# A change to a kernel

A Trainium2 kernel in Tile for eight cores. Each change is traced through the code before it is run; then its result is given, and at the end why.

## The inputs

From the reference program:

~~~python
D_MODEL = 2048
BATCH = 1
SEQ = 256
DEPTH = 2
N_MIXERS = 2
N_A_LAYERS = (DEPTH + 1) // 2
N_B_LAYERS = DEPTH // 2
DA_HEAD_DIM = 128
DA_HEADS = D_MODEL // (2 * DA_HEAD_DIM)
SW_HEAD_DIM = 64
SW_HEADS = D_MODEL // SW_HEAD_DIM
SW_KV_HEADS = SW_HEADS // 8
SW_GROUP = SW_HEADS // SW_KV_HEADS
SW_QKV_WIDTH = (SW_HEADS + 2 * SW_KV_HEADS) * SW_HEAD_DIM
WINDOW = 128
Q_BLOCK = 128
D_FF = 4 * D_MODEL
ROPE_THETA = 10000.0
LN_EPS = 1e-5
ALPHA = (2 * DEPTH) ** 0.25
BETA = (8 * DEPTH) ** -0.25
N_MOD = 6
kernel_name = "hybrid_diffattn_swa_sink_deepnorm_adaln"
_drawn_inputs = setup_float32
def setup_float32(seed: int = 0) -> dict:
    key = jax.random.key(0)
    ks = jax.random.split(key, 24)
    f32 = jnp.float32
    def nrm(k, shape, s):
        return jax.random.normal(k, shape, f32) * s
    D = D_MODEL
    return {
        "x": nrm(ks[0], (BATCH, SEQ, D), 1.0),
        "c": nrm(ks[1], (BATCH, D), 1.0),
        "w_ada": nrm(ks[2], (DEPTH, D, N_MOD * D), 0.2 * D ** -0.5),
        "b_ada": nrm(ks[3], (DEPTH, N_MOD * D), 0.02),
        "ln_mix_g": 1.0 + nrm(ks[4], (DEPTH, D), 0.02),
        "ln_mix_b": nrm(ks[5], (DEPTH, D), 0.02),
        "ln_mlp_g": 1.0 + nrm(ks[6], (DEPTH, D), 0.02),
        "ln_mlp_b": nrm(ks[7], (DEPTH, D), 0.02),
        "w_up": nrm(ks[8], (DEPTH, D, D_FF), D ** -0.5),
        "w_down": nrm(ks[9], (DEPTH, D_FF, D), BETA * D_FF ** -0.5),
        "a_w_qkv": nrm(ks[10], (N_A_LAYERS, D, 3 * D), D ** -0.5),
        "a_w_o": nrm(ks[11], (N_A_LAYERS, D, D), BETA * D ** -0.5),
        "a_lambda_q1": nrm(ks[12], (N_A_LAYERS, DA_HEAD_DIM), 0.1),
        "a_lambda_k1": nrm(ks[13], (N_A_LAYERS, DA_HEAD_DIM), 0.1),
        "a_lambda_q2": nrm(ks[14], (N_A_LAYERS, DA_HEAD_DIM), 0.1),
        "a_lambda_k2": nrm(ks[15], (N_A_LAYERS, DA_HEAD_DIM), 0.1),
        "a_subln_g": 1.0 + nrm(ks[16], (N_A_LAYERS, 2 * DA_HEAD_DIM), 0.02),
        "b_w_qkv": nrm(ks[17], (N_B_LAYERS, D, SW_QKV_WIDTH), D ** -0.5),
        "b_b_qkv": nrm(ks[18], (N_B_LAYERS, SW_QKV_WIDTH), 0.02),
        "b_sinks": nrm(ks[19], (N_B_LAYERS, SW_HEADS), 0.5),
        "b_w_o": nrm(ks[20], (N_B_LAYERS, D, D), BETA * D ** -0.5),
        "b_b_o": nrm(ks[21], (N_B_LAYERS, D), 0.02),
    }
def setup_float32(seed=0):
    import zlib
    import numpy as np
    out = dict(_drawn_inputs(seed))
    spreads = {}
    factors = {'a_lambda_q2': 3.091,
     'a_lambda_k2': 3.1,
     'a_subln_g': 22.42,
     'b_b_qkv': 7.227,
     'b_sinks': 8.0,
     'b_b_o': 3.819}
    for name, (base, spread) in spreads.items():
        noise = np.random.default_rng([zlib.crc32(name.encode()), seed]).standard_normal(out[name].shape)
        drawn = base * np.exp(spread * noise) if base else spread * noise
        out[name] = __import__('jax').numpy.asarray(drawn.astype(out[name].dtype))
    for name, factor in factors.items():
        out[name] = (out[name] * factor).astype(out[name].dtype)
    return out
def setup_inputs():
    return {k: jnp.asarray(v).astype(jnp.bfloat16) for k, v in setup_float32(0).items()}
~~~

## The kernel

This version passes the check below. Parts that the changes do not touch are left out, as marked.

~~~python
import math
import numpy as np
import ml_dtypes
from concourse import mybir, bass
F32 = mybir.dt.float32
BF = mybir.dt.bfloat16
ALU = mybir.AluOpType
ACT = mybir.ActivationFunctionType
AX = mybir.AxisListType.X
EPS = 1e-5
ALPHA = 4.0 ** 0.25
D = 2048
NEG = -1e30
GROUPS = [list(range(8))]
E8 = ("core_a", "core_b", "hbm")
def input_shard_spec():
    col3 = (None, None, E8)
    return {
        "w_up": col3,
        "w_down": (None, E8, None),
        "a_w_o": col3,
        "b_w_o": col3,
        "ln_mix_g": (None, E8),
        "ln_mix_b": (None, E8),
        "b_b_o": (None, E8),
        "b_sinks": (None, E8),
    }
def _tables():
    t = np.arange(256, dtype=np.float64)
    def rope(dim):
        inv = 1.0 / (10000.0 ** (np.arange(0, dim, 2, dtype=np.float64) / dim))
        ang = inv[:, None] * t[None, :]
        c, s = np.cos(ang), np.sin(ang)
        return np.concatenate([c, c], 0), np.concatenate([-s, s], 0)
    ca, sa = rope(128)
    cb, sb = rope(64)
    cb, sb = np.tile(cb, (2, 1)), np.tile(sb, (2, 1))
    i = np.arange(128)
    ident = np.eye(128)
    perm_a = np.zeros((128, 128))
    perm_a[(i + 64) % 128, i] = 1
    perm_b = np.zeros((128, 128))
    perm_b[(i // 64) * 64 + (i % 64 + 32) % 64, i] = 1
    dup = np.zeros((128, 128))
    dup[i % 64, i] = 1
    duprot = np.zeros((128, 128))
    duprot[(i % 64 + 32) % 64, i] = 1
    q, k = i[:, None], i[None, :]
    causal = np.where(k <= q, 0.0, NEG)
    prev = np.where(k > q, 0.0, NEG)
    grp = (i[:, None] // 8 == i[None, :] // 8) / D
    sel = np.zeros((128, 128))
    sel[:8] = i[None, :] % 8 == np.arange(8)[:, None]
    return np.concatenate(
        [ident, perm_a, prev, causal, ca, sa, perm_b, dup, duprot, cb / 8, sb / 8, grp, sel], 1
    ).astype(ml_dtypes.bfloat16)
def kernel(tc, ins, outs):
    nc = tc.nc
    x_in = ins["x"]
    out = outs[0]
    table = nc.inline_tensor(_tables())
    NA, NB = 1024, 1920
    NSEM = 40
    SYNC = mybir.DependencyInfo(mybir.DependencyClass.Sync, mybir.DependencyReason.DATA)
    sp = nc.sync.partition_id()
    ap_ = nc.scalar.partition_id()
    with (
        tc.sbuf_pool(name="w", bufs=13) as wp,
        tc.sbuf_pool(name="c", bufs=1) as cp,
        tc.sbuf_pool(name="t", bufs=2) as tp,
        tc.sbuf_pool(name="z", bufs=3) as zp,
        tc.sbuf_pool(name="res", bufs=3) as rp,
        tc.sbuf_pool(name="pay", bufs=1) as payp,
        tc.psum_pool(name="mm", bufs=4) as pm,
        tc.psum_pool(name="ax", bufs=2) as px,
        tc.psum_pool(name="sc", bufs=2) as psc,
        tc.manual_schedule(engines={mybir.EngineType.PE, mybir.EngineType.Pool, mybir.EngineType.DVE, mybir.EngineType.Activation, mybir.EngineType.SP}),
    ):
        crow = cp.tile([16, 128], BF, name="crow")
        nc.scalar.dma_start(out=crow[:], in_=ins["c"][0].rearrange("(k p) -> k p", p=128))
        cst = cp.tile([128, NB], BF, name="cst")
        csu = cp.tile([128, 256], BF, name="csu")
        nc.scalar.dma_start(out=cst[:, 0:128], in_=table[:, 0:128])
        rowa = cp.tile([12, 256], BF, name="rowa")
        nc.scalar.dma_start(out=rowa[:], in_=ins["b_ada"][:, :].rearrange("l (s n) -> (l s) n", s=6)[:, bass.ds(ap_ * 256, 256)])
        nc.scalar.preload_act_table(ACT.Silu)
        xo = cp.tile([128, 2, 256], BF, name="xo")
        nc.sync.dma_start(out=xo[:], in_=x_in[0][:, bass.ds(sp * 256, 256)].rearrange("(h p) d -> p h d", p=128))
        rowb = cp.tile([8, 256], BF, name="rowb")
        rowc = cp.tile([6, 256], BF, name="rowc")
        nc.vector.memset(rowc[:], 0.0)
        row8 = cp.tile([8, 2, 256], BF, name="row8")
        sink = cp.tile([128, 4], BF, name="sink")
        bq = ins["b_b_qkv"][0]
        def small_loads_b():
            for n, nm in enumerate(("a_lambda_q1", "a_lambda_k1", "a_lambda_q2", "a_lambda_k2")):
                nc.gpsimd.dma_start(out=rowb[n // 2:1 + n // 2, 128 * (n % 2):128 * (n % 2) + 128], in_=ins[nm][:, :])
            nc.gpsimd.dma_start(out=rowb[2:3, :], in_=ins["a_subln_g"][:, :])
            for n, nm in enumerate(("ln_mix_g", "ln_mix_b")):
                nc.gpsimd.dma_start(out=rowb[3 + 2 * n:5 + 2 * n, :], in_=ins[nm][:, :])
            nc.gpsimd.dma_start(out=rowb[7:8, :], in_=ins["b_b_o"][:, :])
        def small_loads_c():
            gp = nc.gpsimd.partition_id()
            for n, nm in enumerate(("ln_mlp_g", "ln_mlp_b")):
                nc.gpsimd.dma_start(out=rowc[2 * n:2 + 2 * n, :], in_=ins[nm][:, bass.ds(gp * 256, 256)])
                nc.gpsimd.dma_start(out=row8[:, n, :], in_=ins[nm][1].rearrange("(c n) -> c n", c=8))
            nc.gpsimd.dma_start(out=rowc[4:5, :], in_=bq[bass.ds(gp * 256, 256)].unsqueeze(0))
            nc.gpsimd.dma_start(out=rowc[5:6, 0:64], in_=bq[bass.ds((gp // 2) * 64 + 2048, 64)].unsqueeze(0))
            nc.gpsimd.dma_start(out=rowc[5:6, 64:128], in_=bq[bass.ds((gp // 2) * 64 + 2304, 64)].unsqueeze(0))
            nc.gpsimd.dma_start(out=sink[:], in_=ins["b_sinks"][0].partition_broadcast(128))
        queue = []
        WINDOW = 4
        units = {}
        def throttled(i):
            if len(queue) >= WINDOW:
                tc.add_manual_dep(i.ins, queue[-WINDOW].ins.name, SYNC, reason="throttle")
            queue.append(i)
        W = {}
        def load(srcs, shape, key):
            t = wp.tile([128, 4096], BF, name="wt", tag="w")
            v = t[:].rearrange("p (a b) -> p a b", b=shape)
            part = 1024 // shape
            for a0 in range(4):
                for n, (s, c0, c1) in enumerate(srcs):
                    sl = slice(a0 * part, a0 * part + part)
                    i = nc.sync.dma_start(out=v[:, sl, c0:c1], in_=s[:, sl, :])
                    throttled(i)
                    if n == 0:
                        units[key + (a0,)] = i
            W[key] = v
        def kview(w):
            return w.rearrange("(k p) n -> p k n", p=128)
        def load_ada(l, s):
            v = kview(ins["w_ada"][l])
            load([(v[:, :, bass.ds(sp * 256 + 2048 * s, 256)], 0, 256)], 256, ("ada", l, s))
        load_ada(0, 1)
        load_ada(0, 0)
        aq = kview(ins["a_w_qkv"][0])
        load([(aq[:, :, bass.ds(sp * 256, 256)], 0, 256)], 256, ("qkv0", 0))
        def load_mlp_up(l, tiles=range(4)):
            v = kview(ins["w_up"][l])
            for n in tiles:
                load([(v[:, :, 256 * n:256 * n + 256], 0, 256)], 256, ("up", l, n))
        def load_mlp_down(l):
            v = kview(ins["w_down"][l])
            for n in range(4):
                load([(v[:, :, 512 * n:512 * n + 512], 0, 512)], 512, ("dn", l, n))
        def load_rest():
            load([(aq[:, :, bass.ds(sp * 256 + 2048, 256)], 0, 256)], 256, ("qkv0", 1))
            throttled(nc.sync.dma_start(out=cst[:, 128:NA], in_=table[:, 128:NA]))
            load([(aq[:, :, bass.ds(sp * 256 + 4096, 256)], 0, 256)], 256, ("qkv0", 2))
            load([(kview(ins["a_w_o"][0]), 0, 256)], 256, ("wo", 0))
            load_ada(0, 2)
            load_ada(0, 4)
            load_ada(0, 3)
            load_mlp_up(0)
            load_mlp_down(0)
            throttled(nc.sync.dma_start(out=cst[:, NA:], in_=table[:, NA:NB]))
            load_ada(0, 5)
            load_ada(1, 1)
            load_ada(1, 0)
            bqv = kview(ins["b_w_qkv"][0])
            load([(bqv[:, :, bass.ds((sp // 2) * 64 + 2048, 64)], 0, 64),
                  (bqv[:, :, bass.ds((sp // 2) * 64 + 2304, 64)], 64, 128)], 256, ("kv1",))
            load([(bqv[:, :, bass.ds(sp * 256, 256)], 0, 256)], 256, ("q1",))
            load_ada(1, 2)
            load([(kview(ins["b_w_o"][0]), 0, 256)], 256, ("wo", 1))
            load_ada(1, 4)
            load_mlp_up(1, (0, 1))
            load_ada(1, 3)
            throttled(nc.sync.dma_start(out=csu[:], in_=table[:, NB:NB + 256]))
            load_mlp_up(1, (2, 3))
            load_ada(1, 5)
            load_mlp_down(1)
        ident = cst[:, 0:128]
        perm_a = cst[:, 128:256]
        wmask = cst[:, 256:512]
        causal = cst[:, 384:512]
        tCA, tSA = cst[:, 512:768], cst[:, 768:1024]
        perm_b = cst[:, 1024:1152]
        dup = cst[:, 1152:1280]
        duprot = cst[:, 1280:1408]
        tCB, tSB = cst[:, 1408:1664], cst[:, 1664:1920]
        warm = cp.tile([128, 4], F32, name="warm")
        nc.vector.memset(warm[:], 0.0)
        ones = cp.tile([128, 128], BF, name="ones")
        nc.vector.memset(ones[:], 1.0)
        onesd = cp.tile([128, 2], BF, name="onesd")
        nc.vector.memset(onesd[:], 1.0 / D)
        epst = cp.tile([128, 1], F32, name="epst")
        nc.vector.memset(epst[:], EPS)
        pc = px.tile([128, 1024], BF, name="pc", tag="ax")
        nc.tensor.transpose(pc[:, 0:16], crow[:], ident[0:16, 0:16])
        cact = cp.tile([128, 16], BF, name="cact")
        nc.scalar.activation(cact[:], pc[:, 0:16], ACT.Silu)
        nc.scalar.preload_act_table_set("natural_log_exp_and_others")
        xT = cp.tile([128, 2, 2, 128], BF, name="xT")
        p = pm.tile([128, 2, 2, 128], BF, name="ptx", tag="mm")
        for h in range(2):
            for j in range(2):
                nc.tensor.transpose(p[:, h, j, :], xo[:, h, j * 128:j * 128 + 128], ident)
        nc.vector.tensor_copy(xT[:], p[:])
        pt = px.tile([128, 1024], BF, name="pt", tag="ax")
        for j in range(2):
            nc.tensor.transpose(pt[:, 12 * j:12 * j + 12], rowa[:, 128 * j:128 * j + 128], ident[0:12, 0:12])
        cola = cp.tile([128, 2, 12], F32, name="cola")
        nc.vector.tensor_copy(cola[:].rearrange("p a b -> p (a b)"), pt[:, 0:24])
        def ada_b(l, s):
            return cola[:, :, 6 * l + s]
        mod = {}
        def ada(l, s):
            ada_mm(l, s)()
        def ada_mm(l, s, pool=None):
            w = W["ada", l, s]
            p = pool.tile([128, 512], F32, name="pada", tag="mm") if pool else px.tile([128, 512], F32, name="pada", tag="ax")
            for j in range(2):
                for k in range(16):
                    nc.tensor.matmul(p[:, j:j + 1], w[:, k, 128 * j:128 * j + 128], cact[:, k:k + 1], start=(k == 0), stop=(k == 15))
            def finish():
                m = cp.tile([128, 2], F32, name=f"mod{l}{s}")
                if s in (1, 2, 4, 5):
                    nc.vector.scalar_tensor_tensor(m[:], p[:, 0:2], 1.0, ada_b(l, s), ALU.add, ALU.add)
                else:
                    nc.vector.tensor_tensor(m[:], p[:, 0:2], ada_b(l, s), ALU.add)
                mod[l, s] = m
            return finish
        HOLDS = [
            (("qkv0", 1, 0), ("h", 0, 1)),
            (("up", 0, 0, 0), ("o", 0, 0)),
            (("up", 0, 1, 0), ("o", 0, 1)),
            (("up", 0, 1, 1), ("u", 0, 0)),
            (("up", 0, 2, 1), ("u", 0, 1)),
            (("ada", 1, 0, 2), ("r", 0, 0)),
            (("kv1", 3), ("v", 0, 0)),
            (("up", 1, 0, 0), ("o", 1, 0)),
            (("ada", 1, 3, 0), ("u", 1, 0)),
        ]
        def dest(shape, name, dt=BF):
            return cp.tile(shape, dt, name=name)
        shared = {}
        distinct = []
        for h in range(2):
            bo = dest([128, 8, 256], f"bo{h}")
            wd = 264 if h == 0 else 260
            bu = dest([128, 8, 264], f"bu{h}")
            br = dest([128, 8, 64], f"br{h}")
            shared["h", 0, h] = bu[:, :, 0:256]
            shared["res", 1, h] = br[:]
            for l in range(2):
                shared["o", l, h] = shared["r", l, h] = bo[:]
                shared["f", 1, h, l] = bu[64 * l:64 * l + 64, :, 0:256]
                shared["r", 2, h, l] = bo[:, :, 128 * l:128 * l + 128]
                shared["u", l, h] = shared["v", l, h] = bu[:, :, 0:wd]
                shared["su", l, h] = shared["sv", l, h] = bu[:, :, wd - 4:wd]
            shared["u", 1, h] = bu[:]
            shared["su", 1, h] = bu[:, :, 260:264]
            distinct += [bo, bu, br]
        xwarm = dest([128, 8, 4], "xwarm", F32)
        xgate = dest([128, 8, 2], "xgate", F32)
        shared["warm"], shared["gate"] = xwarm[:], xgate[:]
        distinct += [xwarm, xgate]
        with tc.collective(replica_groups=GROUPS, shared_outs=[t[:] for t in distinct], sems=NSEM) as cc:
            sems = list(cc.sems)
            def send(key, src, **kw):
                d = shared[key]
                s = sems.pop()
                cc.remote_dma_broadcast_einops(d, src, remote_sem=s, **kw)
                cc.wait_inc(s, 16, acquire=[d])
            AG = dict(repeat="R p f -> S p R f")
            A2A = dict(rearrange="R p S f -> S p R f")
            send("warm", warm[:], **AG)
            small_loads_b()
            ev = {}
            ada(0, 1)
            ada(0, 0)
            for h in range(2):
                pay = payp.tile([128, 264], BF, name="payh", tag=f"pay{h}")
                for j in range(2):
                    ev["h", 0, h] = nc.vector.tensor_scalar(pay[:, 128 * j:128 * j + 128], xT[:, h, j, :], mod[0, 1][:, j:j + 1], mod[0, 0][:, j:j + 1], ALU.mult, ALU.add)
                send(("h", 0, h), pay[:, 0:256], **AG)
            load_rest()
            small_loads_c()
            def columns(rows, n, name):
                pt = px.tile([128, 1024], BF, name="pt" + name, tag="ax")
                for j in range(2):
                    nc.tensor.transpose(pt[:, n * j:n * j + n], rows[:, 128 * j:128 * j + 128], ident[0:n, 0:n])
                c = cp.tile([128, 2, n], F32, name="col" + name)
                nc.vector.tensor_copy(c[:].rearrange("p a b -> p (a b)"), pt[:, 0:2 * n])
                return c
            colb = columns(rowb, 8, "b")
            mix_g, mix_b = [[colb[:, :, 3 + 2 * n + l] for l in range(2)] for n in range(2)]
            bo_col = colb[:, :, 7]
            lam_init = 0.8 - 0.6 * math.exp(-0.3 * 0)
            lpf = cp.tile([128, 2], F32, name="lpf")
            onesf = cp.tile([128, 128], F32, name="onesf")
            nc.vector.memset(onesf[:], 1.0)
            nc.vector.tensor_tensor(lpf[:], colb[:, 0, 0:2], colb[:, 1, 0:2], ALU.mult)
            pl = px.tile([128, 512], F32, name="pl", tag="ax")
            nc.tensor.matmul(pl[:, 0:2], onesf[:], lpf[:], start=True, stop=True)
            lex = cp.tile([128, 2], F32, name="lex")
            nc.scalar.activation(lex[:], pl[:, 0:2], ACT.Exp)
            nlam = cp.tile([128, 1], F32, name="nlam")
            nc.vector.tensor_scalar(nlam[:], lex[:, 1:2], lex[:, 0:1], lam_init, ALU.subtract, ALU.subtract)
            gsub = cp.tile([128, 2], F32, name="gsub")
            nc.vector.tensor_scalar(gsub[:], colb[:, :, 2], 1.0 - lam_init, None, ALU.mult)
            res = {}
            qk, vtok, q1, v1, z, st, hid, ab_up = {}, {}, {}, {}, {}, {}, {}, {}
            k0 = cp.tile([128, 2, 256], BF, name="k0")
            scale_a = 128 ** -0.5
            rot0 = {}
            def qkv0(h):
                d = shared["h", 0, h]
                for m in range(2):
                    qs = tp.tile([128, 2, 128], BF, name="qs", tag="qs", bufs=4)
                    p = pm.tile([128, 2, 128], F32, name="pqk", tag="mm")
                    for n in range(2):
                        for k in range(16):
                            nc.tensor.matmul(p[:, n, :], W["qkv0", m][:, k, 128 * n:128 * n + 128], d[:, k // 2, (k % 2) * 128:(k % 2) * 128 + 128], start=(k == 0), stop=(k == 15))
                    nc.scalar.activation(qs[:], p[:], ACT.Copy, scale=scale_a if m == 0 else 1.0)
                    rot0[h, m] = qs
                    yield
                pv = pm.tile([128, 512], F32, name="pv", tag="mm")
                for k in range(16):
                    nc.tensor.matmul(pv[:, 0:256], d[:, k // 2, (k % 2) * 128:(k % 2) * 128 + 128], W["qkv0", 2][:, k, :], start=(k == 0), stop=(k == 15))
                vt = cp.tile([128, 256], BF, name=f"vt{h}")
                nc.scalar.copy(vt[:], pv[:, 0:256])
                vtok[h] = vt
                yield
            def rope0(h, m):
                hs = slice(h * 128, h * 128 + 128)
                qs = rot0[h, m]
                pr = pm.tile([128, 2, 128], F32, name="prot", tag="mm")
                nc.tensor.matmul(pr[:], perm_a, qs[:], start=True, stop=True)
                t1 = tp.tile([128, 2, 128], BF, name="t1", tag=f"t1{m}")
                t2 = tp.tile([128, 2, 128], BF, name="t2", tag=f"t2{m}")
                nc.vector.tensor_tensor(t1[:], qs[:], tCA[:, hs].unsqueeze(1).to_broadcast([128, 2, 128]), ALU.mult)
                nc.vector.tensor_tensor(t2[:], pr[:], tSA[:, hs].unsqueeze(1).to_broadcast([128, 2, 128]), ALU.mult)
                if m == 0:
                    qk[h] = (t1, t2)
                else:
                    nc.vector.tensor_tensor(k0[:, :, hs], t1[:], t2[:], ALU.add)
            def attn0(h):
                nk = h + 1
                ks = slice(0, 128 * nk)
                s = psc.tile([128, 2, 256], F32, name="s", tag="s")
                for c in range(2):
                    for n in range(2):
                        nc.tensor.matmul(s[:, c, ks], qk[h][n][:, c, :], k0[:, c, ks], start=(n == 0), stop=False)
                    nc.tensor.matmul(s[:, c, h * 128:h * 128 + 128], ident, causal, start=False, stop=True)
                mx = tp.tile([128, 2], F32, name="mx")
                nc.vector.tensor_reduce(mx[:], s[:, 0:2, ks], AX, ALU.max, negate=True)
                e = tp.tile([128, 2, 256], BF, name="e", tag="e")
                sm = tp.tile([128, 2], F32, name="sm")
                for c in range(2):
                    nc.scalar.activation(e[:, c, ks], s[:, c, ks], ACT.Exp, bias=mx[:, c:c + 1], accum_out=sm[:, c:c + 1])
                yield
                rc = tp.tile([128, 3], F32, name="rc")
                nc.vector.reciprocal(rc[:, 0:2], sm[:])
                nc.vector.tensor_scalar(rc[:, 2:3], rc[:, 1:2], nlam[:], None, ALU.mult)
                a = tp.tile([128, 256], BF, name="a")
                nc.vector.tensor_scalar(a[:, ks], e[:, 0, ks], rc[:, 0:1], None, ALU.mult)
                nc.vector.scalar_tensor_tensor(a[:, ks], e[:, 1, ks], rc[:, 2:3], a[:, ks], ALU.mult, ALU.add)
                pt_ = px.tile([128, 1024], BF, name="pat", tag="ax")
                for b in range(nk):
                    nc.tensor.transpose(pt_[:, b * 128:b * 128 + 128], a[:, b * 128:b * 128 + 128], ident)
                aT = tp.tile([128, 256], BF, name="aT")
                nc.vector.tensor_copy(aT[:, ks], pt_[:, ks])
                yield
                po = pm.tile([128, 512], F32, name="po", tag="mm")
                for b in range(nk):
                    nc.tensor.matmul(po[:, 0:256], aT[:, b * 128:b * 128 + 128], vtok[b][:], start=(b == 0), stop=(b == nk - 1))
                sq = tp.tile([128, 256], BF, name="sq")
                rs = tp.tile([128, 1], F32, name="rs")
# ... lines 374 to 376 left out
                on = tp.tile([128, 256], BF, name="on")
                nc.scalar.activation(on[:], po[:, 0:256], ACT.Copy, scale=rs[:])
                yield
                pt_ = px.tile([128, 1024], BF, name="pot", tag="ax")
                o = tp.tile([128, 2, 128], BF, name="o")
                for j in range(2):
                    nc.tensor.transpose(pt_[:, j * 128:j * 128 + 128], on[:, j * 128:j * 128 + 128], ident)
                for j in range(2):
                    ev["o", 0, h] = nc.vector.tensor_scalar(o[:, j, :], pt_[:, j * 128:j * 128 + 128], gsub[:, j:j + 1], None, ALU.mult)
                send(("o", 0, h), o[:].rearrange("p a b -> p (a b)"), **AG)
                yield
            spare = []
            def heat0(n):
                p = px.tile([128, 512], F32, name="heat", tag="ax")
                for _ in range(n):
                    nc.tensor.matmul(p[:], ident, cst[:, 512:1024], start=True, stop=True)
            def heat(n):
                if not spare:
                    spare.append(psc.tile([128, 2, 256], F32, name="s", tag="s"))
                for _ in range(n):
                    nc.tensor.matmul(spare[0][:].rearrange("p a b -> p (a b)"), ident, cst[:, 512:1024], start=True, stop=True)
            k1 = cp.tile([128, 2, 256], BF, name="k1")
            nc.gpsimd.memset(k1[:], 0.0)
            ck = cp.tile([128, 256], BF, name="ck")
            sk = cp.tile([128, 256], BF, name="sk")
            ab_q = cp.tile([128, 3, 2], F32, name="abq")
            def tables1():
                for t, src in ((ck, tCB), (sk, tSB)):
                    nc.vector.tensor_scalar(t[:], src, 8.0, None, ALU.mult)
            def qkv1(h):
# ... lines 407 to 410 left out
                def project(n):
                    p = pm.tile([128, 130], F32, name="pq1", tag="mm")
                    w = W["q1",] if n < 2 else W["kv1",]
                    c0 = 128 * n if n < 2 else 0
                    for k in range(16):
                        nc.tensor.matmul(p[:, 0:wd], w[:, k, c0:c0 + 128], d[:, k // 2, k % 2, 0:wd], start=(k == 0), stop=(k == 15))
                    return p
                def centre(n, p):
                    if h == 0:
                        nc.vector.tensor_tensor(ab_q[:, n, :], p[:, 128:130], abq_bias[:, n, :], ALU.add)
                    t = tp.tile([128, 128], F32, name=f"tq{n}", tag=("tup", "rup", "tq")[n])
                    nc.vector.scalar_tensor_tensor(t[:], st["v", 0, h][:, 0:128], ab_q[:, n, 0:1], p[:, 0:128], ALU.mult, ALU.subtract)
                    return t
                def normalize(n, t):
                    nc.vector.tensor_tensor(t[:], t[:], st["v", 0, h][:, 128:256], ALU.mult)
                    qs = tp.tile([128, 128], BF, name=f"qs1{n}")
                    nc.scalar.activation(qs[:], t[:], ACT.Identity, bias=ab_q[:, n, 1:2], scale=-1.0)
                    return qs
                def rope_q(n, qs):
                    pr = px.tile([128, 128], F32, name="prq", tag="ax")
                    nc.tensor.matmul(pr[:], perm_b, qs[:], start=True, stop=True)
                    t1 = tp.tile([128, 128], BF, name="t11", tag=f"t1{n}")
                    t2 = tp.tile([128, 128], BF, name="t21", tag=f"t2{n}")
                    nc.vector.tensor_tensor(t1[:], qs[:], tCB[:, hs], ALU.mult)
                    nc.vector.tensor_tensor(t2[:], pr[:], tSB[:, hs], ALU.mult)
                    q1[h][n] = (t1, t2)
                def rope_k(kv):
                    pr = px.tile([128, 2, 128], F32, name="prk", tag="ax")
                    nc.tensor.matmul(pr[:, 0, :], dup, kv[:], start=True, stop=True)
                    nc.tensor.matmul(pr[:, 1, :], duprot, kv[:], start=True, stop=True)
                    t3 = tp.tile([128, 128], BF, name="t31")
                    t4 = tp.tile([128, 128], BF, name="t41")
                    nc.vector.tensor_tensor(t3[:], pr[:, 0, :], ck[:, hs], ALU.mult)
                    nc.vector.tensor_tensor(t4[:], pr[:, 1, :], sk[:, hs], ALU.mult)
                    return t3, t4
                def add_k(t3, t4):
                    for n in range(2):
                        rows = slice(64 * n, 64 * n + 64)
                        nc.vector.tensor_tensor(k1[rows, n, hs], t3[rows], t4[rows], ALU.add)
# ... lines 450 to 481 left out
                pvt = px.tile([128, 1024], BF, name="pvt", tag="ax")
                nc.tensor.transpose(pvt[:, 0:128], kv[:], ident)
                yield
                v1[h] = cp.tile([128, 64], BF, name=f"vd{h}")
                nc.scalar.copy(v1[h][:], pvt[:, 64:128])
                yield
            def attn1(h):
# ... lines 489 to 491 left out
                def scores(m):
                    s = spare.pop() if spare else psc.tile([128, 2, 256], F32, name="s", tag="s")
                    nm = tp.tile([128, 2], F32, name=f"nm{m}")
                    e = tp.tile([128, 2, 256], BF, name=f"e1{m}", tag=f"e{m}")
                    sm = tp.tile([128, 2], F32, name=f"sm{m}")
                    es = tp.tile([128, 2], F32, name=f"es{m}")
# ... lines 498 to 509 left out
                def scaled_probs(m):
                    e, sm, es = pairs[m]
                    nc.vector.tensor_tensor(sm[:], sm[:], es[:], ALU.add)
                    nc.vector.reciprocal(sm[:], sm[:])
                    nc.vector.tensor_scalar(e[:, 0, ks], e[:, 0, ks], sm[:, 0:1], None, ALU.mult)
                    if m == 0 or h == 1:
                        nc.vector.tensor_scalar(e[:, 1, ks], e[:, 1, ks], sm[:, 1:2], None, ALU.mult)
                    else:
                        nc.scalar.activation(e[:, 1, ks], e[:, 1, ks], ACT.Copy, scale=sm[:, 1:2])
                def transposed(m):
                    e, sm, es = pairs[m]
                    pt_ = px.tile([128, 2, 2, 128], BF, name="pat1", tag="ax")
                    for n in range(2):
                        for b in range(nk):
                            nc.tensor.transpose(pt_[:, b, n, :], e[:, n, b * 128:b * 128 + 128], ident)
                    pTs[m] = tp.tile([128, 2, 2, 128], BF, name=f"pT{m}")
                    nc.scalar.copy(pTs[m][:, 0:nk], pt_[:, 0:nk])
# ... lines 527 to 544 left out
                o = tp.tile([128, 2, 128], BF, name="o")
                for m in range(2):
                    if h:
                        po = psc.tile([128, 2, 256], F32, name="s", tag="s")[:, 0, 0:128]
                    else:
                        po = pm.tile([128, 128], F32, name="po1", tag="mm")[:]
# ... lines 551 to 553 left out
                    ev["o", 1, h] = nc.scalar.copy(o[:, m, :], po)
                send(("o", 1, h), o[:].rearrange("p a b -> p (a b)"), **AG)
                yield
            def small(shape, name):
                return cp.tile(shape, F32, name=name)
            aff = {}
            def affine(kind, l, g, b, gate, ml, s_sc, s_sh):
                ab = cp.tile([128, 2, 2], BF, name=f"ab{kind}{l}")
                nc.vector.tensor_tensor(ab[:, :, 0], g, mod[ml, s_sc][:], ALU.mult)
                af = small([128, 2], f"af{kind}{l}")
                nc.vector.tensor_copy(af[:], ab[:, :, 0])
                aff[kind, l] = (ab, af, gate)
                def shift():
                    t = small([128, 2], f"abt{kind}{l}")
                    nc.vector.tensor_tensor(t[:], b, mod[ml, s_sc][:], ALU.mult)
                    nc.vector.tensor_tensor(ab[:, :, 1], t[:], mod[ml, s_sh][:], ALU.add)
                if (ml, s_sh) in mod:
                    shift()
                return shift
            def push(kind, l, h, y):
                ab, af, gate = aff[kind, l]
                late = (kind, l) == ("u", 1)
                wd = 130 if h == 0 or late else 128
                whole = payp.tile([128, 264], BF, name="pay", tag=f"pay{h}")[:, 0:2 * wd + 4]
                pay = whole[:, 0:2 * wd].rearrange("p (a b) -> p a b", a=2)
                zt = zp.tile([128, 2, 128], BF, name="z")
                zz = tp.tile([128, 2, 128], BF, name="zz")
                for j in range(2):
                    nc.vector.scalar_tensor_tensor(zt[:, j, :], y[:, j, 0:128], gate[:, j:j + 1], res[kind, l, h][:, j, :], ALU.mult, ALU.add)
                nc.scalar.activation(zz[:], zt[:], ACT.Square)
                for j in range(2):
# ... lines 585 to 591 left out
                ps = px.tile([128, 512], F32, name="pst", tag="ax")
# ... lines 593 to 597 left out
                ev[kind, l, h] = nc.vector.tensor_tensor(whole[:, 2 * wd + 2:2 * wd + 4], ps[:, 0:2], hi, ALU.subtract)
                send((kind, l, h), whole, **AG)
                yield
            def rstd_of(mean, name):
                nv = tp.tile([128, 1], F32, name="nv" + name)
                nc.vector.tensor_scalar(nv[:], mean[:, 0:1], mean[:, 0:1], mean[:, 1:2], ALU.mult, ALU.subtract)
                rs = tp.tile([128, 1], F32, name="rs" + name)
                nc.scalar.activation(rs[:], nv[:], ACT.Ln, bias=epst[:], scale=-1.0)
                nc.scalar.activation(rs[:], rs[:], ACT.Exp, scale=-0.5)
                return rs
            def stats(kind, l, h):
                d = shared["s" + kind, l, h]
                ss = tp.tile([128, 2], F32, name="ss")
                nc.vector.tensor_reduce(ss[:], d.rearrange("p r (a f) -> p f r a", a=2), mybir.AxisListType.XY, ALU.add)
                rs = rstd_of(ss, "t")
                dg = tp.tile([128, 3, 128], BF, name="dg")
                nc.vector.tensor_scalar(dg[:, 0, :], ident, ss[:, 0:1], None, ALU.mult)
                yield
                nc.vector.tensor_scalar(dg[:, 1, :], ident, rs[:], None, ALU.mult)
                nc.vector.scalar_tensor_tensor(dg[:, 2, :], ident, rs[:], dg[:, 1, :], ALU.mult, ALU.subtract)
                yield
                ps = px.tile([128, 512], F32, name="pst2", tag="ax")
                nc.tensor.matmul(ps[:, 0:256], ones[:], dg[:, 0:2, :], start=True, stop=False)
                nc.tensor.matmul(ps[:, 128:256], ones[:], dg[:, 2, :], start=False, stop=True)
                t = zp.tile([128, 256], F32, name="st")
                nc.scalar.copy(t[:], ps[:, 0:256])
                st[kind, l, h] = t
                yield
            def residual(kind, l, h, nkey, ga, ba):
                s_ = st[kind, l, h]
                t = tp.tile([128, 2, 128], F32, name="rt", tag="rt")
                r = rp.tile([128, 2, 128], F32, name="res", tag="res")
                nc.vector.tensor_tensor(t[:], z[kind, l, h][:], s_[:, 0:128].unsqueeze(1).to_broadcast([128, 2, 128]), ALU.subtract)
                nc.vector.tensor_tensor(t[:], t[:], s_[:, 128:256].unsqueeze(1).to_broadcast([128, 2, 128]), ALU.mult)
                for j in range(2):
                    nc.scalar.activation(r[:, j, :], t[:, j, :], ACT.Identity, bias=ba[:, j:j + 1], scale=ga[:, j:j + 1])
                res[nkey + (h,)] = r
            def scaled(tag, src, m, add=None):
                r = small([128, 2], f"scl{tag}")
                if add is None:
                    nc.vector.tensor_scalar(r[:], src, m, None, ALU.mult)
                else:
                    nc.vector.scalar_tensor_tensor(r[:], src, m, add, ALU.mult, ALU.add)
                return r
            def wo(l, h):
                d = shared["o", l, h].rearrange("p r (j t) -> p r j t", j=2)
                p = pm.tile([128, 2, 256], F32, name="pwo", tag="mm")
                for j in range(2):
                    for k in range(16):
                        nc.tensor.matmul(p[:, j, 0:128], W["wo", l][:, k, j * 128:j * 128 + 128], d[:, k // 2, k % 2, :], start=(k == 0), stop=(k == 15))
                    yield
                yield from push("u", l, h, p)
            held = {}
            def up(l, h, lag=1):
                late = l == 1
                wd = 130 if h == 0 or late else 128
                used = 129 if late else wd
                d = shared["u", l, h][:, :, 0:2 * wd].rearrange("p r (j t) -> p r j t", j=2)
                if h == 0:
                    hid[l] = cp.tile([128, 8, 256], BF, name="hid")
                    ab_up[l] = small([128, 8, 2], f"abup{l}")
                s_, done = None, 0
                def close(n, t):
                    r = tp.tile([128, 128], F32, name="rup", tag="rup4", bufs=3)
                    nc.scalar.activation(r[:], t[:], ACT.Relu, bias=ab_up[l][:, n, 1:2], scale=-1.0)
                    nc.scalar.activation(hid[l][:, n, h * 128:h * 128 + 128], r[:], ACT.Square)
                def close_first(n):
                    t = held.pop(n)
                    nc.vector.tensor_tensor(hid[l][:, n, 0:128], t[:], t[:], ALU.mult)
                def finish(n, t):
                    nc.vector.tensor_tensor(t[:], t[:], s_[:, 128:256], ALU.mult)
                    if late and h == 0:
                        held[n] = t
                        return
                    close(n, t)
                ps, ts = {}, {}
                def evac(n):
                    if late:
                        nc.vector.tensor_copy(ab_up[l][:, n, h:h + 1], ps[n][:, 128:129])
                        if h:
                            nc.scalar.activation(held[n][:], held[n][:], ACT.Relu, bias=ab_up[l][:, n, 1:2], scale=-1.0)
                    elif h == 0:
                        nc.vector.tensor_copy(ab_up[l][:, n, :], ps[n][:, 128:130])
                    if n:
                        finish(n - 1, ts[n - 1])
                    if late and h == 0:
                        ts[n] = tp.tile([128, 128], F32, name="tuph", tag="tuph", bufs=8)
                    else:
                        ts[n] = tp.tile([128, 128], F32, name="tup", tag="tup4", bufs=3)
                    nc.vector.scalar_tensor_tensor(ts[n][:], s_[:, 0:128], ab_up[l][:, n, 0:1], ps[n][:, 0:128], ALU.mult, ALU.subtract)
                    if late and h and n:
                        close_first(n - 1)
                    if n == 7:
                        finish(7, ts[7])
                        if late and h:
                            close_first(7)
                for n in range(8):
                    w = W["up", l, n // 2]
                    c0 = (n % 2) * 128
                    ps[n] = p = pm.tile([128, 512], F32, name="pup", tag="mm")
                    for k in range(16):
                        nc.tensor.matmul(p[:, 0:used], w[:, k, c0:c0 + 128], d[:, k // 2, k % 2, 0:used], start=(k == 0), stop=(k == 15))
                    if n >= lag:
                        s_ = st["u", l, h]
                        todo = n + 1 if n == 7 else n
                        for m in range(done, todo):
                            evac(m)
                        done = todo
                    yield
            def down0(h):
                src = cp.tile([128, 8, 256], BF, name=f"dsrc{h}")
                for g in range(4):
                    w = W["dn", 0, g]
                    for f in range(4):
                        if f % 2 == 0:
                            p = pm.tile([128, 2, 128], F32, name="pdn", tag="mm")
                        for k in range(8):
                            nc.tensor.matmul(p[:, f % 2, :], w[:, k, f * 128:f * 128 + 128], hid[0][:, k, h * 128:h * 128 + 128], start=(k == 0), stop=(k == 7))
                        if f % 2:
# ... lines 717 to 722 left out
                            if (g, f) == (3, 3):
                                send(("r", 0, h), src[:], **A2A)
                            yield
            def fold0(h):
                d = shared["r", 0, h]
                p = pm.tile([128, 2, 128], F32, name="pfold", tag="mm")
                for r in range(8):
                    nc.tensor.matmul(p[:].rearrange("p a b -> p (a b)"), ident, d[:, r, :], start=(r == 0), stop=(r == 7))
                yield
                yield from push("v", 0, h, p)
            def resend(h):
                r = res["t", 1, h]
                src = cp.tile([128, 8, 2, 2, 16], BF, name=f"rsrc{h}")
                for j in range(2):
                    v = r[:, j, :].rearrange("p (s t) -> p s t", s=8)
                    nc.vector.tensor_copy(src[:, :, 0, j, :], v)
                    nc.vector.tensor_tensor(src[:, :, 1, j, :], v, src[:, :, 0, j, :], ALU.subtract)
                send(("res", 1, h), src[:].rearrange("p s a j t -> p s (a j t)"), **A2A)
            turn = [0]
            def down1(h):
                whole = cp.tile([128, 2, 8, 16, 8], BF, name=f"dsrc{h}")
                order = [(c, half) for c in range(8) for half in range(2)]
                if h:
                    steps = ((0, 0), (0, 1), (2, 0), (4, 0), (6, 0), (2, 1), (4, 1), (6, 1))
                    order = [(c + i, half) for c, half in steps for i in range(2)]
                ps = {}
                def evac(q):
                    c, half = order[q]
                    dst = whole[:, half, :, :, c]
                    s_ = ps[q].rearrange("p (s t) -> p s t", s=8)
                    gt = xgate[:, c, half:half + 1]
                    if q % 2:
                        ev["last"] = nc.vector.tensor_scalar(dst, s_, gt, None, ALU.mult)
                    else:
                        nc.scalar.activation(dst, s_, ACT.Copy, scale=gt)
                    if c == 7:
                        send(("r", 2, h, half), whole[:, half].rearrange("p s t c -> p s (t c)"), **A2A)
                for q in range(16):
                    c, half = order[q]
                    n = 2 * c + half
                    w = W["dn", 1, n // 4]
                    f = n % 4
                    if turn[0] // 2 % 2:
                        p = px.tile([128, 512], F32, name="pdl", tag="ax")[:, 0:128]
                    else:
                        p = pm.tile([128, 512], F32, name="pdl", tag="mm")[:, 0:128]
                    turn[0] += 1
                    ps[q] = p
                    for k in range(8):
                        nc.tensor.matmul(p, w[:, k, f * 128:f * 128 + 128], hid[1][:, k, h * 128:h * 128 + 128], start=(k == 0), stop=(k == 7))
                    if q % 2 == 0:
                        continue
                    evac(q - 1)
                    evac(q)
                    yield
            grow = cp.tile([128, 2, 256], F32, name="grow")
            def rows1():
                pr = pm.tile([128, 512], F32, name="prow", tag="mm")
                nc.tensor.matmul(pr[:], sel8, row8[:].rearrange("p a b -> p (a b)"), start=True, stop=True)
                nc.vector.tensor_copy(grow[:].rearrange("p a b -> p (a b)"), pr[:])
                nc.vector.tensor_copy(grpf[:], csu[:, 0:128])
            sel8 = csu[0:8, 128:256]
            grpf = small([128, 128], "grpf")
            def tail(h):
                dr = shared["res", 1, h].rearrange("p c (a j t) -> p a j t c", a=2, j=2)
                rst = tp.tile([128, 2, 2, 128], BF, name="rst")
                nc.vector.tensor_copy(rst[:].rearrange("p a j (t c) -> p (a j) t c", c=8), dr.rearrange("p a j t c -> p (a j) t c"))
                yield
                ps, sums = [], []
                for j in range(2):
                    d = shared["r", 2, h, j]
                    if h:
                        p = pm.tile([128, 128], F32, name="pfl", tag="mm")[:]
                    else:
                        p = psc.tile([128, 2, 256], F32, name="s", tag="s")[:, 0, 0:128]
                    for a in range(2):
                        nc.tensor.matmul(p, rst[:, a, j, :], ident, start=(a == 0), stop=False)
                    for r in range(8):
                        nc.tensor.matmul(p, d[:, r, :], ident, start=False, stop=(r == 7))
                    sp_ = tp.tile([128, 2], F32, name=f"sfp{j}")
                    junk = tp.tile([128, 128], BF, name="junk")
                    nc.scalar.activation(junk[:], p, ACT.Square, accum_out=sp_[:, 1:2])
                    nc.vector.tensor_reduce(sp_[:, 0:1], p, AX, ALU.add)
                    ps.append(p)
                    sums.append(sp_)
                    yield
                pg = px.tile([128, 512], F32, name="pg", tag="ax")
                for j in range(2):
                    nc.tensor.matmul(pg[:, 0:2], grpf[:], sums[j][:], start=(j == 0), stop=(j == 1))
                t = [tp.tile([128, 128], F32, name=f"tf{j}") for j in range(2)]
                def scale(j):
                    nc.vector.scalar_tensor_tensor(t[j][:], ps[j], pg[:, 0:1], grow[:, 0, 128 * j:128 * j + 128], ALU.subtract, ALU.mult)
                rs = rstd_of(pg, "f")
                scale(0)
                scale(1)
                fo = tp.tile([128, 256], BF, name="fo")
                for j in range(2):
                    nc.vector.scalar_tensor_tensor(fo[:, 128 * j:128 * j + 128], t[j][:], rs[:], grow[:, 1, 128 * j:128 * j + 128], ALU.mult, ALU.add)
                for g in range(2):
                    send(("f", 1, h, g), fo[64 * g:64 * g + 64], **AG)
                dst = out[0][h * 128:h * 128 + 128, :].flatten().rearrange("(r p n) -> p r n", r=8, n=256)
                for g in range(2):
                    i = nc.sync.dma_start(out=dst[64 * g:64 * g + 64], in_=shared["f", 1, h, g])
                    if h == 0:
                        tc.add_manual_dep(i.ins, ev["last"].ins.name, SYNC, reason="hold")
                yield
            def go(g, n=99):
                for _ in range(n):
                    if next(g, g) is g:
                        break
            qa, qb, aa, ab_ = qkv0(0), qkv0(1), attn0(0), attn0(1)
            go(qa, 1)
            go(qb, 1)
            go(qa, 1)
            rope0(0, 0)
            rope0(0, 1)
            go(qb, 1)
            go(qa)
            go(aa, 1)
            rope0(1, 0)
            go(qb)
            go(aa, 1)
            rope0(1, 1)
            heat0(1)
            go(aa, 1)
            heat0(2)
            go(ab_, 1)
            go(aa)
            mod02 = ada_mm(0, 2, pm)
            mod04 = ada_mm(0, 4, pm)
            heat0(3)
            go(ab_, 1)
            mod02()
            mod04()
            for h in range(2):
                res["u", 0, h] = rp.tile([128, 2, 128], F32, name="res", tag="res")
                nc.vector.tensor_scalar(res["u", 0, h][:], xT[:, h], ALPHA, None, ALU.mult)
            heat0(2)
            go(ab_, 1)
            heat0(2)
            wa, wb = wo(0, 0), wo(0, 1)
            shift0 = affine("u", 0, mix_g[0], mix_b[0], mod[0, 2], 0, 4, 3)
            go(wa, 1)
            go(ab_)
            go(wa, 1)
            mod03 = ada_mm(0, 3, pm)
            go(wa, 1)
            mod03()
            shift0()
            go(wa)
            colc = columns(rowc, 6, "c")
            mlp_g, mlp_b = [[colc[:, :, 2 * n + l] for l in range(2)] for n in range(2)]
            abq_bias = cp.tile([128, 3, 2], F32, name="abqb")
            nc.vector.memset(abq_bias[:], 0.0)
            nc.vector.tensor_copy(abq_bias[:, 0:2, 1], colc[:, :, 4])
            nc.vector.tensor_copy(abq_bias[:, 2:3, 1], colc[:, 0:1, 5])
            nsink = cp.tile([128, 4], F32, name="nsink")
            nc.vector.tensor_scalar(nsink[:], sink[:], -1.0, None, ALU.mult)
            sinkf = cp.tile([128, 4], F32, name="sinkf")
            nc.vector.tensor_copy(sinkf[:], sink[:])
            ga0 = scaled("a", mix_g[0], ALPHA)
            ba0 = scaled("b", mix_b[0], ALPHA)
            heat0(4)
            go(wb)
            ua, ub = up(0, 0), up(0, 1)
            sa, sb = stats("u", 0, 0), stats("u", 0, 1)
            go(ua, 1)
            go(sa)
            go(ua, 5)
            go(sb, 2)
            go(ua)
            go(ub, 1)
            go(sb)
            go(ub, 2)
            residual("u", 0, 0, ("v", 0), ga0, ba0)
            go(ub, 3)
            da, db = down0(0), down0(1)
            go(da, 4)
            go(ub)
            tables1()
            go(da)
            ada(0, 5)
            go(db, 2)
            ada(1, 1)
            shift0 = affine("v", 0, mlp_g[0], mlp_b[0], mod[0, 5], 1, 1, 0)
            fa, fb = fold0(0), fold0(1)
            go(fa, 2)
            ada(1, 0)
            shift0()
            go(fa)
            go(db, 1)
            residual("u", 0, 1, ("v", 0), ga0, ba0)
            go(db, 2)
            qa, qb = qkv1(0), qkv1(1)
            aa, ab_ = attn1(0), attn1(1)
            sa, sb = stats("v", 0, 0), stats("v", 0, 1)
            go(sa, 2)
            go(qa, 1)
            go(db, 1)
            go(sa)
            go(qa, 1)
            go(db)
            go(qa, 1)
            go(qa, 2)
            mod12 = ada_mm(1, 2, pm)
            go(qa, 1)
            go(qa, 1)
            go(aa, 1)
            go(fb, 1)
            go(qa, 1)
            go(fb, 1)
            go(aa, 1)
            mod12()
            heat(2)
            go(fb)
            heat(6)
            go(qa)
            go(aa, 1)
            heat(1)
            go(aa, 1)
            go(aa)
            wa, wb = wo(1, 0), wo(1, 1)
            heat(2)
            go(qb, 1)
            go(sb, 1)
            go(sb, 1)
            ga1 = scaled("a1", mlp_g[0], ALPHA)
            gb = small([128, 2], "gbo")
            nc.vector.tensor_tensor(gb[:], mod[1, 2][:], bo_col, ALU.mult)
            ba1 = scaled("b1", mlp_b[0], ALPHA, gb[:])
            go(qb, 1)
            go(sb)
            residual("v", 0, 0, ("u", 1), ga1, ba1)
            mod14 = ada_mm(1, 4, pm)
            go(qb, 1)
            mod14()
            shift1 = affine("u", 1, mix_g[1], mix_b[1], mod[1, 2], 1, 4, 3)
            go(wa, 3)
            go(qb, 2)
            go(wa)
            go(qb, 1)
            heat(7)
            go(qb, 1)
            go(ab_, 1)
            go(ab_, 1)
            go(qb)
            ua, ub = up(1, 0, 2), up(1, 1)
            sa, sb = stats("u", 1, 0), stats("u", 1, 1)
            go(ua, 1)
            go(ab_, 1)
            go(sa, 1)
            go(ua, 1)
            go(ab_, 1)
            go(sa, 1)
            go(ab_)
            rows1()
            go(sa)
            residual("v", 0, 1, ("u", 1), ga1, ba1)
            ga2 = scaled("a2", mix_g[1], ALPHA)
            ba2 = scaled("b2", mix_b[1], ALPHA)
            go(ua, 1)
            mod13 = ada_mm(1, 3)
            mod13()
            shift1()
            go(ua, 1)
            go(wb, 3)
            go(ua, 1)
            go(wb)
            go(ua, 3)
            go(sb, 2)
            go(ua)
            go(ub, 1)
            go(sb)
            go(ub, 1)
            residual("u", 1, 0, ("t", 1), ga2, ba2)
            go(ub, 1)
            resend(0)
            go(ub, 1)
            go(ub)
            ada(1, 5)
            send("gate", mod[1, 5][:], **AG)
            da, db = down1(0), down1(1)
            ta, tb = tail(0), tail(1)
            go(da, 2)
            residual("u", 1, 1, ("t", 1), ga2, ba2)
            go(db, 1)
            go(da, 1)
            resend(1)
            go(da, 1)
            go(db, 1)
            go(da, 2)
            go(ta, 1)
            go(db, 1)
            go(da)
            go(tb, 1)
            go(db, 2)
            go(ta, 1)
            go(db, 1)
            go(ta, 1)
            go(db)
            go(tb, 1)
            go(ta)
            spare[:] = [pm.tile([128, 2, 256], F32, name="heat", tag="mm")]
            heat(3)
            go(tb)
            for unit, event in HOLDS:
                tc.add_manual_dep(units[unit].ins, ev[event].ins.name, SYNC, reason="hold")
~~~

## The check

Each version is built for the chip and then run in the instruction-level simulator with its race detector on. The run must end, and the outputs must be finite and agree with the reference within bounds. A version can fail by a data race, a semaphore race, a deadlock, NaN or inf, wrong values, a read of memory that it has not written, or a refusal by the build. The simulator fills memory that was never written with NaN and refuses most reads of bytes that still belong to an earlier tile. Tile gives a tile its slot at its first write; tiles of one tag take their slots in the order in which the code first writes them, while other ready work may be reordered; a deadlock over slots is found when the kernel is built.

## Change 1, to the kernel above

~~~diff
--- before.py
+++ after.py
@@ -167,9 +167,10 @@
             load([(kview(ins["b_w_o"][0]), 0, 256)], 256, ("wo", 1))
             load_ada(1, 4)
             load_mlp_up(1, (0, 1))
+            throttled(nc.sync.dma_start(out=csu[:], in_=table[:, NB:NB + 256]))
+            load_mlp_up(1, (2,))
             load_ada(1, 3)
-            throttled(nc.sync.dma_start(out=csu[:], in_=table[:, NB:NB + 256]))
-            load_mlp_up(1, (2, 3))
+            load_mlp_up(1, (3,))
             load_ada(1, 5)
             load_mlp_down(1)
         ident = cst[:, 0:128]
@@ -233,7 +234,7 @@
             (("ada", 1, 0, 2), ("r", 0, 0)),
             (("kv1", 3), ("v", 0, 0)),
             (("up", 1, 0, 0), ("o", 1, 0)),
-            (("ada", 1, 3, 0), ("u", 1, 0)),
+            (("up", 1, 2, 0), ("u", 1, 0)),
         ]
         def dest(shape, name, dt=BF):
             return cp.tile(shape, dt, name=name)
@@ -966,31 +967,32 @@
             go(ab_, 1)
             go(ab_, 1)
             go(qb)
-            ua, ub = up(1, 0, 2), up(1, 1)
+            ua, ub = up(1, 0, 3), up(1, 1)
             sa, sb = stats("u", 1, 0), stats("u", 1, 1)
-            go(ua, 1)
+            go(ua, 2)
             go(ab_, 1)
             go(sa, 1)
             go(ua, 1)
             go(ab_, 1)
+            go(ab_)
             go(sa, 1)
-            go(ab_)
             rows1()
             go(sa)
+            go(ua, 1)
             residual("v", 0, 1, ("u", 1), ga1, ba1)
             ga2 = scaled("a2", mix_g[1], ALPHA)
             ba2 = scaled("b2", mix_b[1], ALPHA)
-            go(ua, 1)
+            go(ua, 2)
             mod13 = ada_mm(1, 3)
             mod13()
             shift1()
-            go(ua, 1)
             go(wb, 3)
-            go(ua, 1)
+            heat(1)
             go(wb)
-            go(ua, 3)
+            go(ua)
             go(sb, 2)
-            go(ua)
+            ada(1, 5)
+            send("gate", mod[1, 5][:], **AG)
             go(ub, 1)
             go(sb)
             go(ub, 1)
@@ -999,8 +1001,6 @@
             resend(0)
             go(ub, 1)
             go(ub)
-            ada(1, 5)
-            send("gate", mod[1, 5][:], **AG)
             da, db = down1(0), down1(1)
             ta, tb = tail(0), tail(1)
             go(da, 2)
~~~

### Trace

1. The diff, hunk by hunk.
 - Load order: the `csu` table load and `("up",1,2)` now precede `("ada",1,3)`; `("up",1,3)` follows it. Touches pool "w" (13 slots), the SP queue and the throttle chain.
 - `HOLDS`: the hold on `ev["u",1,0]` moves from unit `("ada",1,3,0)` to `("up",1,2,0)`.
 - Main order: `up(1, 0, 3)` instead of lag 2, with the first steps regrouped (pm tag "mm", 4 banks). `go(ab_)` moves before the second `go(sa,1)`. The residual follows one more step of `ua`.
 - `go(wb,3)` follows `ua` n=5; a new `heat(1)` (psc tag "s") follows it; `go(ua)` finishes before `go(sb,2)`.
 - `ada(1,5)` and `send("gate", ...)` move ahead of `ub` and of `resend(0)`.

2. Weight slots. Counting from `("ada",0,1)` as 0: dn(0,0..3) are 13..16, ada05 17, ada11 18, ada10 19, kv1 20, q1 21, ada12 22, wo1 23, ada14 24, up10 25, up11 26. The new tail is up12 27, ada13 28, up13 29, ada15 30, dn(1,·) 31..34. With 13 slots, 27 to 34 all have a slot once the tiles up to 21 (q1) are released. The last readers of 13 to 21 are `down0(1)`, `ada(0,5)`, `ada(1,1)`, `ada(1,0)` and `qkv1(1)`, all of which PE meets before `up(1,0)`. No load waits for a reader that stands behind its own data.

3. Does the order of use match the order of load? PE now uses up10 (n=0,1), up11 (n=2,3), up12 (n=4,5), then `ada_mm(1, 3)`, then up13 (n=6,7), then `ada(1,5)`. That is exactly the load order, so PE never waits for a load behind one whose slot depends on PE going further.

4. The hold. `units[key + (a0,)] = i` gives `("up",1,2,0)`, so the lookup succeeds. SP stops at up12 until the last tensor_tensor of `push("u",1,0,...)`. Could that push need something from SP behind the stop? It needs `W["wo",1]` (23), `mod[1,2]` (22), `mod[1,4]` (24) and `res["u",1,0]`; all are loaded or computed from loads before 27. `go(wa)` precedes the creation of `ua`, so on PE nothing from up10 onward stands in front of it. Part of push is left out, but its position in the order is not changed. No cycle.

5. `csu` before its readers. `rows1` reads `csu[0:8, 128:256]` and `csu[:, 0:128]`. The load still writes `csu[:]` from columns 1920:2176 of the table, and now stands before the hold, so it depends on less. `throttled` makes it wait for the load four entries earlier, which is already queued. The bytes have a writer ahead of the reads.

6. Lag 3 and the four "mm" banks. `go(ua, 2)` writes ps0 and ps1; `go(ua, 1)` writes ps2; `if n >= lag` is false for n = 0, 1, 2. `rows1` then takes `prow`, the fourth bank. `go(ua, 1)` at n=3 asks for a fifth tile, ps3, before any evac has been issued. Does this jam?
 - If prow's bank is reused, its only reader is the `tensor_copy` into `grow`, which stands on DVE before the evacs and waits only for the prow matmul.
 - If banks go strictly in rotation, ps3 waits for ps0, released by `evac(0)`. That evac is on DVE and reads ps0 and `st["u",1,0]`, not ps3. The stats matmul stands on PE before ps3, so DVE can reach evac(0) while PE waits.
 Neither rotation closes a cycle.

7. Does `ab_` need a fifth bank while ps0..ps2 are live? For h=1 the visible `po` comes from `psc`, the transposes from px. Some lines of attn1 are left out; they are not judged. A tile of "mm" used and released there would still find the fourth bank, since prow comes after it.

8. Values of the late path. At n=3, `todo = n` = 3, so evac(0), (1), (2) run; `finish(n - 1, ...)` reads ts0 and ts1. At n=5 evac(4) runs. At n=7, `todo = 8`, evac(6) and evac(7), then `finish(7, ...)`. Steps number 2+1+1+2 = 6, then `go(ua)` covers 6 and 7. `st["u",1,0]` is set by the third stage of `sa`: two single steps and then `go(sa)`, before n=3. `tuph` has 8 buffers for eight held tiles. All of `held` is filled before `ub` starts.

9. Shift. `shift1()` still precedes `go(wb,3)`, so `ab[:, :, 1]` is written before push("u",1,1) can send it. In `up(1,0)` evac copies only column 128 into `ab_up[l][:, n, 0:1]`, the scale column, so the early evacs do not read the missing shift. mod13 has its data from load 28, after load 27 that PE has already used.

10. `ab_` against `sa`. The second step of `sa` is only DVE work on `dg`, with no px tile, so moving `go(ab_)` ahead of it changes no px tenancy. The send of `("o",1,1)` now comes ahead of that step, on every core alike.

11. `heat(1)`. `heat(7)` left one spare, and `scores` does `spare.pop()`, so the list is empty and a new psc tile is taken. The matmul has `start=True` and reads ident and `cst[:, 512:1024]`, both loaded long since. Is the tile held forever? Its last access is this matmul, because `spare[:] = [...]` replaces it before the next heat. `tail(0)` later takes two "s" tiles; the heat tile is free by then and the two `po` tiles were copied by ACT. It fills one 2 KiB bank, and the two psc banks are disjoint from pm and px.

12. Pending wb. At `go(wb,3)` only ps5 is unevacuated, so `pwo` has a bank. ps6 and ps7 follow as evac(5) and the push release theirs.

13. Early gate. `ada(1,5)` takes one px tile; `go(sb,2)` holds none. DVE meets the first stages of `sb` first, which wait for `("u",1,1)`; that was sent by `go(wb)` earlier on every core. `send` pops its own semaphore and waits for 16; the number of sends is unchanged and the order is the same on all eight cores, so no semaphore is shared. `xgate` is a separate tile, written once, first read in `down1` after the acquire. A gate wait before `resend(0)` depends only on `mod[1,5]`, which needs nothing from `resend`.

14. Remaining tiles. `res` and `rt` are first written in the same order as before; the residual for v01 reads z and st still within three buffers (st v01 is followed by only u10 and u11).

15. Weighing. No fault was followed to a failure. The riskiest new access is the write of ps3 while ps0..ps2 are unread; it is closed by prow's `tensor_copy` into `grow`, or by `evac(0)` being independent of ps3. Next comes the moved hold, closed by push("u",1,0) needing no load from 27 on. The forecast is that the run ends with agreeing outputs; what doubt is left lies in the omitted lines of attn1 and push.

Verdict before the run: it passes the check (chance of passing: 88 in 100).

### Result

The version passed the check.

## Why change 1 passed

A near version deadlocked:

~~~text
concourse.bass_interp.DeadlockException: Deadlock detected!
Tile prow_2496 (needed by I-2497, InstMatmult from kernel.py::782) is waiting for a slot of tag 'mm' of pool 'mm' (bufs=4); all of that tag's slots are held by pup_2380, pup_2397, pup_2434, pup_2462.
If the tiles on a line above must be live at the same time, raise bufs= for their tag or give some of them another tag.
Core 0, ins I-2498, InstTensorCopy from kernel.py::783 deadlocked waiting for instruction I-2497, InstMatmult from kernel.py::782 to complete in instruction I-2498
[cut]
~~~

From that version to this one:

~~~diff
--- before.py
+++ after.py
@@ -968,5 +968,5 @@
             go(ab_, 1)
             go(qb)
-            ua, ub = up(1, 0, 4), up(1, 1)
+            ua, ub = up(1, 0, 3), up(1, 1)
             sa, sb = stats("u", 1, 0), stats("u", 1, 1)
             go(ua, 2)
@@ -975,9 +975,9 @@
             go(ua, 1)
             go(ab_, 1)
-            go(ua, 1)
             go(ab_)
             go(sa, 1)
             rows1()
             go(sa)
+            go(ua, 1)
             residual("v", 0, 1, ("u", 1), ga1, ba1)
             ga2 = scaled("a2", mix_g[1], ALPHA)
~~~

The place most likely to break is `rows1()`, which takes a tile of tag "mm" while several `pup` tiles are still unread. The pool has `bufs=4`. With `up(1, 0, 3)`, the test `if n >= lag` fails for n = 0, 1 and 2, so three banks are held. Only three `ua` steps run before `rows1()`, so `prow` gets the fourth bank. Its `tensor_copy` into `grow` needs no evac. At n=3 the fifth tile is asked for after that, and `evac(0)`, on DVE after the two copies of `rows1()`, needs only ps0 and `st["u",1,0]`, which `go(sa)` has already produced.

The near version used lag 4 and ran a fourth step of `ua`, by a second `go(ua, 1)`, before `rows1()`. Four `pup` tiles then held every slot, as the message lists: `prow_2496` waits, held by pup_2380, pup_2397, pup_2434, pup_2462. The evacs that would free them come later in DVE order than I-2498, the copy that waits for I-2497.

The rule, from the code and the message: under `tc.manual_schedule`, tiles unread before a blocking request must number fewer than the tag's slots where the request's own reader stands ahead of their evacs on the same listed engine. The two differing hunks, the lag and the moved `go(ua, 1)`, restore that; `go(sa)` must also precede n=3, which reads `st`. Tile found that deadlock, so that version gave no program.

On a chip. No chip run of this version is shown, and a pass in the simulator leaves that open.

The trace in hindsight. The forecast was right, and step 6 decided it: three live `pup` tiles, `prow` fourth, ps3 fifth, with `grow`'s copy ahead of the evacs. The load numbers in 2, the step counts in 8 and the bank count in 12 recount correctly.

Step 13 is false in "waits for 16" and in "A gate wait before `resend(0)` depends only on `mod[1,5]`": `wait_inc` executes nothing there, and the count of 16 comes from eight senders at 2 each; only this core's later accesses of `xgate`, and the end of the kernel, wait.

Step 1 miscounts the residual: it now follows four steps of `ua` where it followed two, so two more and not one. The last sentence of step 12 is also wrong: with only ps5 and `pwo` live, two banks are left for ps6 and ps7, so they wait neither for `evac(5)` nor for the push.

Steps 4, 7, 9 and 11 lean partly on left-out lines of push, attn1 and scores. The result settles those doubts for the simulator only.

To carry over. To carry over, under `tc.manual_schedule`: when an evacuation lag grows, count the tag's unread tiles at every other request for that tag before the first evac; where they fill all its slots, check that the request's own reader does not stand ahead of that evac on the same engine, and that nothing the evac needs stands behind the request on the request's engine.
